# A change to a kernel

A Trainium2 kernel in Tile for eight cores. Each change is traced through the code before it is run; then its result is given, and at the end why.

## The inputs

From the reference program:

~~~python
D_MODEL = 1024
BATCH = 1
SEQ = 256
DEPTH = 2
HEAD_DIM = 64
N_HEADS_A = 4
N_HEADS_B = 6
N_HEADS_C = 6
WIDTH_A = N_HEADS_A * HEAD_DIM
WIDTH_B = N_HEADS_B * HEAD_DIM
WIDTH_C = N_HEADS_C * HEAD_DIM
MIX_WIDTH = WIDTH_A + WIDTH_B + WIDTH_C
DIFF_DIM = HEAD_DIM // 2
ROPE_THETA = 500000.0
ROPE_FRACTION = 4
Q_BLOCK = 128
DILATED_CONFIGS = ((128, 1), (512, 4), (2048, 16))
SW_BLOCK = 64
GRID_W = 64
NA_ROWS_MAX = 8
NA_COLS = 16
D_FF_DENSE = 2816
N_EXPERTS = 8
TOP_K = 2
D_FF_EXPERT = 3584
N_DENSE = (DEPTH + 1) // 2
N_MOE = DEPTH // 2
DEEPNORM_ALPHA = (2 * DEPTH) ** 0.25
DEEPNORM_BETA = (8 * DEPTH) ** -0.25
LN_EPS = 1e-5
NEG = -1e30
kernel_name = 'hybrid_diff_dilated_natten_moe_encoder'
_drawn_inputs = setup_float32
def setup_float32(seed: int = 0) -> dict:
    key = jax.random.key(0)
    ks = jax.random.split(key, 18)
    D = D_MODEL
    f32 = jnp.float32
    def nrm(k, shape, scale):
        return jax.random.normal(k, shape, f32) * scale
    col_scale = np.ones(3 * MIX_WIDTH, np.float32)
    off = 0
    for w in (WIDTH_A, WIDTH_B, WIDTH_C):
        col_scale[off + 2 * w: off + 3 * w] = DEEPNORM_BETA
        off += 3 * w
    return {
        'x': nrm(ks[0], (BATCH, SEQ, D), 1.0),
        'w_in': nrm(ks[1], (DEPTH, D, 3 * MIX_WIDTH), D ** -0.5) * jnp.asarray(col_scale),
        'w_out': nrm(ks[2], (DEPTH, MIX_WIDTH, D), MIX_WIDTH ** -0.5 * DEEPNORM_BETA),
        'beta_mix': 1.0 + nrm(ks[3], (DEPTH, MIX_WIDTH), 0.02),
        'diff_lambda': nrm(ks[4], (DEPTH, 4, DIFF_DIM), 0.1),
        'diff_norm_g': 1.0 + nrm(ks[5], (DEPTH, HEAD_DIM), 0.02),
        'na_rpb': nrm(ks[6], (DEPTH, N_HEADS_C, 2 * NA_ROWS_MAX - 1, 2 * NA_COLS - 1), 0.02),
        'ln1_g': 1.0 + nrm(ks[7], (DEPTH, D), 0.02),
        'ln1_b': nrm(ks[8], (DEPTH, D), 0.02),
        'ln2_g': 1.0 + nrm(ks[9], (DEPTH, D), 0.02),
        'ln2_b': nrm(ks[10], (DEPTH, D), 0.02),
        'ffn_w_gate': nrm(ks[11], (N_DENSE, D, D_FF_DENSE), D ** -0.5),
        'ffn_w_up': nrm(ks[12], (N_DENSE, D, D_FF_DENSE), D ** -0.5),
        'ffn_w_down': nrm(ks[13], (N_DENSE, D_FF_DENSE, D), D_FF_DENSE ** -0.5 * DEEPNORM_BETA),
        'moe_w_router': nrm(ks[14], (N_MOE, D, N_EXPERTS), D ** -0.5),
        'moe_w_gate': nrm(ks[15], (N_MOE, N_EXPERTS, D, D_FF_EXPERT), D ** -0.5),
        'moe_w_up': nrm(ks[16], (N_MOE, N_EXPERTS, D, D_FF_EXPERT), D ** -0.5),
        'moe_w_down': nrm(ks[17], (N_MOE, N_EXPERTS, D_FF_EXPERT, D), D_FF_EXPERT ** -0.5 * DEEPNORM_BETA),
    }
def setup_float32(seed=0):
    import zlib
    import numpy as np
    out = dict(_drawn_inputs(seed))
    spreads = {}
    factors = {'beta_mix': 7.239, 'diff_lambda': 3.895, 'diff_norm_g': 8.0, 'na_rpb': 64.0}
    for name, (base, spread) in spreads.items():
        noise = np.random.default_rng([zlib.crc32(name.encode()), seed]).standard_normal(out[name].shape)
        drawn = base * np.exp(spread * noise) if base else spread * noise
        out[name] = __import__('jax').numpy.asarray(drawn.astype(out[name].dtype))
    for name, factor in factors.items():
        out[name] = (out[name] * factor).astype(out[name].dtype)
    return out
def setup_inputs():
    return {k: jnp.asarray(v).astype(jnp.bfloat16) for k, v in setup_float32(0).items()}
~~~

## The kernel

This version passes the check below. Parts that the changes do not touch are left out, as marked.

~~~python
import math
import numpy as np
import ml_dtypes
import concourse.bass as bass
from concourse import mybir
BF = mybir.dt.bfloat16
F32 = mybir.dt.float32
I32 = mybir.dt.int32
ALU = mybir.AluOpType
AF = mybir.ActivationFunctionType
AX = mybir.AxisListType
ALL = [list(range(8))]
NEG = -1e30
ALPHA = 4 ** 0.25
EPS = 1e-5
GUW = 10752
NMIN = 48
S8 = ("core_a", "core_b", "hbm")
def input_shard_spec():
    return {
        "w_out": (None, S8, None),
        "beta_mix": (None, S8),
        "ffn_w_gate": (None, None, S8),
        "ffn_w_up": (None, None, S8),
        "ffn_w_down": (None, S8, None),
        "moe_w_gate": (None, None, None, S8),
        "moe_w_up": (None, None, None, S8),
        "moe_w_down": (None, None, S8, None),
    }
def _bf(a):
    return np.ascontiguousarray(np.asarray(a, np.float32).astype(ml_dtypes.bfloat16))
def _kind(core):
    return "A" if core < 2 else ("B" if core < 5 else "C")
def _log_table():
    logs = np.log(np.array([1.0, 2.0, 3.0]))
    best = None
    for c in np.linspace(-2, 2, 8001):
        v = (logs + c).astype(np.float32)
        q = v.astype(ml_dtypes.bfloat16).astype(np.float32)
        d = q - v
        err = d.max() - d.min()
        if best is None or err < best[0]:
            best = (err, q)
    return best[1]
# ... lines 45 to 48 left out
    bias = np.zeros((8, 128, 2, 256), np.float32)
# ... lines 50 to 76 left out
        sc = 32 ** -0.5 if kd == "A" else 0.125
# ... lines 78 to 97 left out
    def bits(a):
        return np.ascontiguousarray(a.reshape(8, 128, -1).astype(np.float32)).view(np.uint16)
    tab = np.concatenate([_bf(perm).view(np.uint16), _bf(bias).reshape(8, 128, 512).view(np.uint16), bits(flags), bits(rope)], 2)
    return np.ascontiguousarray(tab).view(np.float32)
def kernel(tc, ins, outs):
    nc = tc.nc
    out = outs[0]
    V, A, G, T = nc.vector, nc.scalar, nc.gpsimd, nc.tensor
# ... lines 106 to 123 left out
    with contextlib.ExitStack() as es:
        cp = es.enter_context(tc.sbuf_pool(name="const", bufs=1))
        sm = es.enter_context(tc.sbuf_pool(name="small", bufs=2))
        mw = es.enter_context(tc.sbuf_pool(name="moew", bufs=1))
        mg = es.enter_context(tc.sbuf_pool(name="moeg", bufs=6))
        pm = es.enter_context(tc.psum_pool(name="pm", bufs=4))
# ... lines 130 to 132 left out
        sp = early.enter_context(tc.sbuf_pool(name="work", bufs=1))
        def after(dma, marker):
            if marker is not None:
                tc.add_manual_dep(dma.ins, marker.ins.name, mybir.DependencyInfo(
                    mybir.DependencyClass.Sync, mybir.DependencyReason.DATA), reason="prefetch")
        def bcast(outt, int_, **kw):
            with tc.collective(replica_groups=ALL, shared_outs=[outt], sems=1) as cc:
                (recv,) = cc.sems
                inc = cc.remote_dma_broadcast_einops(outt, int_, remote_sem=recv, **kw)
                cc.wait_inc(recv, inc, acquire=[outt])
        SPD = nc.sync.dma_start
        pid = nc.sync.partition_id()
# ... lines 145 to 149 left out
        E = [mg.tile([128, GUW], BF, name=f"E{i}", tag="mg") for i in range(2)]
# ... lines 151 to 155 left out
        def load_win(l, j):
            return SPD(wins[l][:, j], ins["w_in"][l].rearrange("(k p) f -> p k f", p=128)[:, :, bass.ds(qoff + j * st, 128)])
        x = ins["x"]
        pidV = nc.vector.partition_id()
        AD = nc.scalar.dma_start
        tiny = cp.tile([128, 1], F32, name="tiny")
        V.memset(tiny[:], 0.0)
        def table(fn, marker=None):
            t_ = sm.tile([128, 1], F32, name="tt")
            a_ = A.activation(t_[:], tiny[:], fn)
            after(a_, marker)
            return a_
        tb0 = table(AF.Exp)
        cb = cp.tile([128, 320], BF, name="cb")
        ident, jrev = cb[:, 0:128], cb[:, 128:256]
        selt = cb[:, 256:320].rearrange("p (c m) -> p c m", c=2)
        xtok = sp.tile([128, 2, 1024], BF, name="xtok", tag="rcv")
# ... lines 173 to 176 left out
        tabf = sp.tile([128, 848], F32, name="tab")
# ... lines 178 to 185 left out
        rpb = [sp.tile([128, 2, 2, 256], BF, name=f"rg{l}") for l in range(2)]
        pidA = nc.scalar.partition_id()
        cheadA = (pidA - 5) * ((pidA + 3) // 8) * 2
        def load_rpb(l, hs, dma=SPD, ch=chead, cs=(0, 1), bs=(0, 1)):
            for h in hs:
                for c in cs:
                    for b in bs:
                        src = bass.AP(rt[0].tensor, (ch + h) * 465 + l * 6 * 465 + (6 - 2 * c + b) * 31 - 48, [[1, 64], [31, 4], [1, 64]])
                        d_ = dma(rpb[l][64 * b:64 * b + 64, h, c, :].rearrange("p (r k) -> p r k", r=4), src)
                        if dma is AD:
                            after(d_, tb0)
            return d_
# ... lines 198 to 200 left out
        dl = cp.tile([128, 2, 128], BF, name="dl")
        AD(dl[:], ins["diff_lambda"].rearrange("l a d -> l (a d)").partition_broadcast(128))
        bet = cp.tile([128, 2], BF, name="bet")
        AD(bet[:], ins["beta_mix"].rearrange("l p -> p l"))
        gn = cp.tile([128, 2], BF, name="gn")
# ... lines 206 to 209 left out
        xres_b = sp.tile([128, 256], BF, name="xres_b")
# ... lines 211 to 213 left out
        selqt = cp.tile([4, 128], BF, name="selqt")
        SPD(selqt[:], d_selq[:, :])
        lnp = sp.tile([4, 4, 2, 256], BF, name="lnp", tag="xa")
        for i, nm in enumerate(("ln1_g", "ln1_b", "ln2_g", "ln2_b")):
            SPD(lnp[:, i], ins[nm].rearrange("l (q f) -> q l f", q=4))
        cf = cp.tile([128, 776], F32, name="cf")
        SPD(cf[:], d_cf[:, :])
        identf, onesb, iota, onesf = cf[:, 0:128], cf[:, 128:256], cf[:, 256:768], cf[:, 768:776]
# ... lines 222 to 224 left out
        def q_(cost, fn):
            pending.append((cost, fn))
        def issue(budget, marker):
            while pending and pending[0][0] <= budget:
                cost, fn = pending.pop(0)
                budget -= cost
                after(fn(), marker)
        def issue_upto(n, marker):
            while pending and not (len(wgus) == n and pending[0][0] == 1.39 and len(pending) % 6 == 0):
                cost, fn = pending.pop(0)
                after(fn(), marker)
        wr = cp.tile([128, 8, 8], BF, name="wr")
        mb = cp.tile([128, 512], BF, name="mb")
        g2b = cp.tile([128, 2, 128], BF, name="g2b")
        upper, ones_b = mb[:, 0:128], mb[:, 128:256]
        aI = mb[:, 256:512].rearrange("p (i m) -> p i m", i=2)
        wdp = mw.tile([128, 4, 1024], BF, name="wdp")
        wgus = []
        def ld_gu(e, nm, o, h):
            if o == 0 and h == 0:
                w = mg.tile([128, GUW], BF, name="wgu", tag="mg")
                wgus.append(w)
            ks = slice(4 * h, 4 * h + 4)
            wv = wgus[e][:, 0:7680].rearrange("p (k f) -> p k f", k=8)
            d_ = SPD(wv[:, ks, o:o + 448], ins[nm][0, e].rearrange("(k p) f -> p k f", p=128)[:, ks])
            if o and h:
                merges.append((e, lambda wv=wv: G.tensor_copy(wv[:, :, 448:512], wv[:, :, 896:960])))
            return d_
        def ld_dn(e, a, n):
            return SPD(wgus[e][:, 7680:10752].rearrange("p (k f) -> p k f", k=3)[:, a:a + n], ins["moe_w_down"][0, e, a * 128:(a + n) * 128, :].rearrange("(k p) f -> p k f", p=128))
        merges = []
        def merge_upto(e, marker):
            while merges and merges[0][0] <= e:
                after(merges.pop(0)[1](), marker)
# ... lines 259 to 278 left out
        zero = cp.tile([128, 128], BF, name="zero")
        zmov = cp.tile([128, 512], BF, name="zmov")
        V.memset(zero[:], 0.0)
        V.memset(zmov[:], 0.0)
        marks = {}
        def warm(n, marker):
            pool_, tg_ = (pm, "m") if marks.get("pb_closed") else (pb, "big")
            wt_ = pool_.tile([128, 512], F32, name="warm", tag=tg_)
            for _ in range(n):
                after(T.matmul(wt_[:], zero[:], zmov[:], start=True, stop=True), marker)
        issue(5.3, None)
        warm(6, None)
        xT = sp.tile([128, 8, 256], BF, name="xT", tag="xc")
        for half in range(2):
            tp = pm.tile([128, 4, 256], BF, name="tp0", tag="m")
            for c in range(2):
                for k in range(4):
                    T.transpose(tp[:, k, c * 128:(c + 1) * 128], xtok[:, c, (half * 4 + k) * 128:(half * 4 + k + 1) * 128], ident)
            V.tensor_copy(xT[:, half * 4:half * 4 + 4, :], tp[:])
        nlam, fvec = [], []
        def make_lam(l):
            li = 0.8 - 0.6 * math.exp(-0.3 * l)
            pr = sm.tile([128, 2, 32], F32, name="pr")
            d4 = dl[:, l, :].rearrange("p (a b d) -> p a b d", a=2, b=2)
            V.tensor_tensor(pr[:], d4[:, :, 0, :], d4[:, :, 1, :], op=ALU.mult)
            ss = sm.tile([128, 2], F32, name="ss")
            V.tensor_reduce(ss[:], pr[:], axis=AX.X, op=ALU.add)
            ee = sm.tile([128, 2], F32, name="ee")
            A.activation(ee[:], ss[:], AF.Exp)
            df = sm.tile([128, 1], F32, name="df")
            V.scalar_tensor_tensor(df[:], ee[:, 1:2], -li, ee[:, 0:1], op0=ALU.add, op1=ALU.subtract)
            nl = cp.tile([128, 1], F32, name=f"nlam{l}")
            V.tensor_tensor(nl[:], df[:], flg[:, 0:1], op=ALU.mult)
            nlam.append(nl)
            t0 = sm.tile([128, 1], F32, name="t0")
            V.tensor_scalar(t0[:], gn[:, l:l + 1], 1.0 - li, -1.0, op0=ALU.mult, op1=ALU.add)
            V.tensor_scalar(t0[:], t0[:], flg[:, 0:1], 1.0, op0=ALU.mult, op1=ALU.add)
            fv = cp.tile([128, 1], F32, name=f"fv{l}")
            V.tensor_tensor(fv[:], t0[:], bet[:, l:l + 1], op=ALU.mult)
            fvec.append(fv)
        lnb = sp.tile([128, 4, 2, 256], BF, name="lnb")
        def make_lnb(mk):
            for i in range(4):
                ps = pm.tile([128, 512], F32, name="ps", tag="m")
                after(T.matmul(ps[:], selqt[:], lnp[:, i].rearrange("p a f -> p (a f)"), start=True, stop=True), mk)
                A.copy(lnb[:, i].rearrange("p a f -> p (a f)"), ps[:])
        mhalf = cp.tile([128, 1], F32, name="mhalf")
        V.memset(mhalf[:], -0.5)
        make_lam(0)
        make_lam(1)
        jrevC = sp.tile([128, 128], BF, name="jrevC")
        V.tensor_scalar(jrevC[:], jrev, flg[:, 2:3], None, op0=ALU.mult)
        def attention(l, mov, stat):
# ... lines 332 to 335 left out
            for i in (1, 0):
                ps = pm.tile([128, 256], F32, name="qk%d" % i, tag="m")
                for k in range(8):
                    mk = T.matmul(ps[:], w[:, i, k, :], mov(k), start=(k == 0), stop=(k == 7))
                    if i == 1 and k == 0:
                        first = mk
                qk.append(ps)
            v_ps = pm.tile([128, 2, 128], F32, name="v_ps", tag="m")
            for j, i in enumerate((1, 0)):
                bf = sp.tile([128, 256], BF, name="qkb%d" % i, tag="qkb%d" % i)
                A.copy(bf[:], qk[j][:])
                t1 = sp.tile([128, 256], F32, name="t1", tag="t1%d" % i)
                V.tensor_tensor(t1[:], qk[j][:], rope[:, 0, :], op=ALU.mult)
                rp = pm.tile([128, 256], F32, name="rp", tag="m")
                T.matmul(rp[:], perm, bf[:], start=True, stop=True)
                t2 = sp.tile([128, 256], F32, name="t2", tag="t2%d" % i)
                V.tensor_tensor(t2[:], rp[:], rope[:, 1, :], op=ALU.mult)
                r = sp.tile([128, 256], BF, name="qkr%d" % i, tag="qkr%d" % i)
                V.tensor_tensor(r[:], t1[:], t2[:], op=ALU.add)
                qkr.append(r)
            kr, qr = qkr
            for c in range(2):
                for k in range(8):
                    T.matmul(v_ps[:, c, :], stat(k, c), w[:, 2, k, :], start=(k == 0), stop=(k == 7))
            v_sb = sp.tile([128, 2, 128], BF, name="v_sb", tag="v_sb")
            qm = sp.tile([128, 2, 2, 256], BF, name="qm", tag="qm")
            for m in range(2):
                V.tensor_scalar(qm[:, 0, m, :], qr[:], flg[:, 3 + m:4 + m], None, op0=ALU.mult)
            for m in range(2):
                A.activation(qm[:, 1, m, :], qr[:], AF.Copy, scale=flg[:, 5 + m:6 + m])
            A.copy(v_sb[:], v_ps[:])
            p_sb = [sp.tile([128, 2, 2, 256], BF, name="p_sb%d" % h, tag="p_sb%d" % h) for h in range(2)]
            sums = [sm.tile([128, 2, 2], F32, name="sums%d" % h) for h in range(2)]
            rs = sm.tile([128, 2, 2], F32, name="rs")
            coef = sm.tile([128, 2, 2], F32, name="coef")
            nmx = [[sm.tile([128, 2], F32, name="nmx%d%d" % (h, m)) for m in range(2)] for h in range(2)]
            s0c = [sm.tile([128, 2], F32, name="s0c%d" % h) for h in range(2)]
            pc = sp.tile([128, 2, 2, 256], BF, name="pc", tag="pc")
            pT = sp.tile([128, 2, 2, 256], BF, name="pT", tag="pT")
            ssq = [sm.tile([128, 2], F32, name="ssq%d" % h) for h in range(2)]
            bas = sm.tile([128, 2, 2], F32, name="bas")
            fac = [sm.tile([128, 2], F32, name="fac%d" % h) for h in range(2)]
            osq = sp.tile([128, 2, 64], F32, name="osq", tag="osq")
            on = sp.tile([128, 2, 2, 64], BF, name="on", tag="on")
            ms_ = tc.manual_schedule(engines={mybir.EngineType.DVE, mybir.EngineType.Activation})
            ms_.__enter__()
            for h in range(2):
                for m in range(2):
                    s_ps = pb.tile([128, 2, 256], F32, name="s_ps", tag="big")
                    for c in range(2):
                        T.matmul(s_ps[:, c, :], jrev, cbias[:, c, :], start=True, stop=False)
                        T.matmul(s_ps[:, c, :], jrevC[:], rpb[l][:, h, c, :], start=False, stop=False)
                        s_last = T.matmul(s_ps[:, c, :], qm[:, h, m, c * 128:(c + 1) * 128], kr[:], start=False, stop=True)
                    V.tensor_reduce(nmx[h][m][:], s_ps[:], axis=AX.X, op=ALU.max, negate=True)
                    for c in range(2):
                        exp_i = A.activation(p_sb[h][:, m, c, :], s_ps[:, c, :], AF.Exp, bias=nmx[h][m][:, c:c + 1], accum_out=sums[h][:, m, c:c + 1])
            o_l = []
            def scale_o(h):
                V.tensor_tensor(on[:, :, h, :], o_l[h][:], fac[h][:].rearrange("p (c o) -> p c o", o=1).to_broadcast([128, 2, 64]), op=ALU.mult)
            pts = [None, None]
            def mix(h):
                V.reciprocal(rs[:, h], sums[h][:, 1])
                V.scalar_tensor_tensor(coef[:, h], sums[h][:, 0], nlam[l][:], rs[:, h], op0=ALU.mult, op1=ALU.mult)
                pts[h] = pm.tile([128, 2, 256], BF, name="pt_ps", tag="m")
                for c in range(2):
                    V.scalar_tensor_tensor(pc[:, h, c, :], p_sb[h][:, 1, c, :], coef[:, h, c:c + 1], p_sb[h][:, 0, c, :], op0=ALU.mult, op1=ALU.add)
                    for kc in range(2):
                        T.transpose(pts[h][:, kc, c * 128:(c + 1) * 128], pc[:, h, c, kc * 128:(kc + 1) * 128], ident)
            def weigh(h):
                V.tensor_copy(pT[:, h], pts[h][:])
                o_ps = pm.tile([128, 2, 64], F32, name="o_ps", tag="m")
                o_l.append(o_ps)
                for c in range(2):
                    for kc in range(2):
                        mko = T.matmul(o_ps[:, c, :], pT[:, h, kc, c * 128:(c + 1) * 128], v_sb[:, kc, 64 * h:64 * h + 64], start=(kc == 0), stop=(kc == 1))
                for c in range(2):
                    A.activation(osq[:, c, :], o_ps[:, c, :], AF.Square, accum_out=ssq[h][:, c:c + 1])
                return mko
            def norm(h):
                V.scalar_tensor_tensor(bas[:, h], ssq[h][:], flg[:, 8:9], s0c[h][:], op0=ALU.mult, op1=ALU.add)
                G.tensor_tensor(fac[h][:], bas[:, h], mhalf[:].to_broadcast([128, 2]), op=ALU.pow)
            def den2(h):
                V.scalar_tensor_tensor(s0c[h][:], sums[h][:, 0], flg[:, 1:2], sums[h][:, 0], op0=ALU.mult, op1=ALU.mult)
            warm(4, s_last)
            mix(0)
            den2(0)
            mk0 = weigh(0)
            warm(2, mk0)
            mix(1)
            den2(1)
            norm(0)
            mk1 = weigh(1)
            scale_o(0)
            warm(6, mk1)
            norm(1)
            scale_o(1)
            ot_ps = pm.tile([128, 256], BF, name="ot_ps", tag="m")
            for c in range(2):
                T.transpose(ot_ps[:, c * 128:(c + 1) * 128], on[:, c].rearrange("p h d -> p (h d)"), ident)
            oT = sp.tile([128, 256], BF, name="oT", tag="oT")
            V.tensor_scalar(oT[:], ot_ps[:], fvec[l][:], None, op0=ALU.mult)
            ms_.__exit__(None, None, None)
            return first, lambda c, hf, ps: T.matmul(ps, oT[:, c::2], w_out[:, hf * 512:(hf + 1) * 512], start=True, stop=True)
        def rs_ln(proj, xres, gi, nm, npre, pool=None):
            src = sp.tile([128, 2, 1024], BF, name="src", tag="src")
            for hf in range(2):
                for c in range(2):
                    ps = pm.tile([128, 512], F32, name="part", tag="m")
                    proj(c, hf, ps[:])
                    mk = (V.tensor_copy if c == 0 else A.copy)(src[:, c, hf * 512:(hf + 1) * 512], ps[:])
            issue(npre, mk)
            warm(6 if nm != "a" else 2, mk)
            if nm == "a":
                make_lnb(mk)
            if nm == "c":
                router_bias(mk)
            rcv = sp.tile([128, 2, 1024], BF, name="rcv" + nm, tag="rcv")
            bcast(rcv[:], src[:], rearrange="R (S t) c f -> S (R t) c f")
            stp = pm.tile([128, 2], F32, name="stp", tag="m")
            T.matmul(stp[:], onesb, flg[:, 11:13], start=True, stop=False)
            y = pm.tile([128, 256], F32, name="y", tag="m")
            for q in range(4):
                for c in range(2):
                    mky = T.matmul(y[32 * q:32 * q + 32, :], selt[:, c, :], rcv[:, c, 256 * q:256 * q + 256], start=(c == 0), stop=(c == 1))
            marks["src"] = mk
            warm(2, mky)
            z = sp.tile([128, 256], F32, name="z", tag="z")
            st2 = sm.tile([128, 2], F32, name="st2")
            V.scalar_tensor_tensor(z[:], xres[:], ALPHA, y[:], op0=ALU.mult, op1=ALU.add, accum_out=st2[:, 0:1])
            junk = sp.tile([128, 256], F32, name="junk", tag="zg")
            A.activation(junk[:], z[:], AF.Square, accum_out=st2[:, 1:2])
            T.matmul(stp[:], onesb, st2[:], start=False, stop=True)
            var = sm.tile([128, 1], F32, name="var")
            mean = sm.tile([128, 2], F32, name="mean")
            mk = V.tensor_copy(mean[:], stp[:])
            if nm != "c":
                warm(3, mk)
            V.scalar_tensor_tensor(var[:], mean[:, 0:1], mean[:, 0:1], mean[:, 1:2], op0=ALU.mult, op1=ALU.subtract, reverse1=True)
            rstd = sm.tile([128, 1], F32, name="rstd" + nm)
            G.tensor_tensor(rstd[:], var[:], mhalf[:], op=ALU.pow)
            g_, b_ = lnb[:, 2 * (gi % 2), gi // 2, :], lnb[:, 2 * (gi % 2) + 1, gi // 2, :]
            zg = sp.tile([128, 256], F32, name="zg", tag="zg")
            V.scalar_tensor_tensor(zg[:], z[:], mean[:, 0:1], g_, op0=ALU.subtract, op1=ALU.mult)
            xb = (pool or sp).tile([128, 256], BF, name="xb", tag="xb")
            V.scalar_tensor_tensor(xb[:], zg[:], rstd[:], b_, op0=ALU.mult, op1=ALU.add)
            def residual():
                xn = (pool or sp).tile([128, 256], F32, name="xn" + nm, tag="xn" + nm)
                V.scalar_tensor_tensor(xn[:], zg[:], rstd[:], b_, op0=ALU.mult, op1=ALU.add)
                return xn
            if nm == "c":
                return xb, zg, rstd
            return xb, residual
        wrf = cp.tile([128, 8, 8], F32, name="wrf")
        lgb = cp.tile([32, 8], F32, name="lgb")
        def router_bias(mk):
            after(G.tensor_copy(wrf[:], wr[:]), mk)
            bt_ps = pm.tile([128, 2, 128], BF, name="bt_ps", tag="m")
            for j in range(2):
                after(T.transpose(bt_ps[:, j, :], lnb[:, 1, 1, j * 128:(j + 1) * 128], ident), mk)
            bT = sp.tile([128, 2, 128], BF, name="bT", tag="junk2")
            A.copy(bT[:], bt_ps[:])
            lb = pm.tile([32, 8], F32, name="lb", tag="m")
            for k in range(8):
                q, j = k // 2, k % 2
                T.matmul(lb[:], bT[:, j, 32 * q:32 * q + 32], wr[:, k, :], start=(k == 0), stop=(k == 7))
            A.copy(lgb[:], lb[:])
        def gather_T(xb, nm, need_stat, npre):
            tp = pm.tile([128, 2, 128], BF, name="tp", tag="m")
            for j in range(2):
                T.transpose(tp[:, j, :], xb[:, j * 128:(j + 1) * 128], ident)
            xs = sp.tile([128, 256], BF, name="xs", tag="xs")
            mk = V.tensor_copy(xs[:].rearrange("p (q j t) -> p j q t", q=4, j=2), tp[:].rearrange("p j (q t) -> p j q t", q=4))
            issue(npre, mk)
            warm(7, mk)
            xa = sp.tile([128, 8, 256], BF, name="xa" + nm, tag="xa")
            bcast(xa[:], xs[:], repeat="R p f -> S p R f")
            mov = lambda k: xa[:, :, k * 32:(k + 1) * 32]
            if not need_stat:
                return mov, None
            xc = sp.tile([128, 8, 256], BF, name="xc" + nm, tag="xc")
            xav = xa[:].rearrange("p r (k t) -> p k r t", k=8)
            for i in range(4):
                (A.copy if i == 3 else V.tensor_copy)(xc[:, 2 * i:2 * i + 2, :].rearrange("p k (r t) -> p k r t", r=8), xav[:, 2 * i:2 * i + 2])
            stat = lambda k, c: xc[:, k, c * 128:(c + 1) * 128]
            return mov, stat
        _, proj = attention(0, lambda k: xT[:, k, :], lambda k, c: xT[:, k, c * 128:(c + 1) * 128])
        xres0 = sp.tile([128, 256], F32, name="xres0", tag="xres0")
        G.tensor_copy(xres0[:], xres_b[:])
        xb, res = rs_ln(proj, xres0, 0, "a", 4.5)
        mov, _ = gather_T(xb, "a", False, 11.4)
        xn = res()
        hF = sp.tile([128, 3, 256], BF, name="hF")
        for fc in range(3):
            n = 128 if fc < 2 else 96
            hp = pm.tile([128, 2, 256], F32, name="hp", tag="m")
            for i, wt in enumerate((wgF, wuF)):
                for k in range(8):
                    T.matmul(hp[0:n, i, :], wt[:, k, fc * 128:fc * 128 + n], mov(k), start=(k == 0), stop=(k == 7))
            th = sp.tile([128, 256], F32, name="th", tag=("z", "th1")[fc % 2])
            lastsilu = A.activation(th[0:n, :], hp[0:n, 0, :], AF.Silu)
            V.tensor_tensor(hF[0:n, fc, :], th[0:n, :], hp[0:n, 1, :], op=ALU.mult)
        table(AF.Exp, lastsilu)
        def proj_ffn(c, hf, ps):
            for fc in range(3):
                n = 128 if fc < 2 else 96
                T.matmul(ps, hF[0:n, fc, c::2], wdF[0:n, fc, hf * 512:(hf + 1) * 512], start=(fc == 0), stop=(fc == 2))
        xb, res = rs_ln(proj_ffn, xn, 1, "b", 5.0)
        mov, stat = gather_T(xb, "b", True, 18.5)
        xn = res()
        _, proj = attention(1, mov, stat)
        xb, zgc, rstdc = rs_ln(proj, xn, 2, "c", 4.0, mw)
        tf_ps = pm.tile([128, 2, 128], F32, name="tf_ps", tag="m")
        for j in range(2):
            T.transpose(tf_ps[:, j, :], zgc[:, j * 128:(j + 1) * 128], identf)
        xnT = mw.tile([128, 2, 128], F32, name="xnT")
        mk = A.copy(xnT[:], tf_ps[:])
        xt1 = mw.tile([128, 2, 1024], BF, name="xt1")
        with tc.collective(replica_groups=ALL, shared_outs=[xt1[:]], sems=1) as cc:
            (recv,) = cc.sems
            inc = 0
            for q in range(4):
                inc += cc.remote_dma_broadcast_einops(xt1[:, :, 256 * q:256 * q + 256], xb[32 * q:32 * q + 32, :], remote_sem=recv, repeat="R (t c) f -> S (R t) c f", sizes={"c": 2})
            cc.wait_inc(recv, inc, acquire=[xt1[:]])
        early.close()
        pbs.close()
        marks["pb_closed"] = True
        pg = es.enter_context(tc.psum_pool(name="pg", bufs=1))
        sp = es.enter_context(tc.sbuf_pool(name="moe", bufs=1))
        lg = pm.tile([32, 8], F32, name="lg", tag="m")
# ... lines 565 to 567 left out
        lgs = sm.tile([32, 8], F32, name="lgs")
        mk = V.scalar_tensor_tensor(lgs[:], lg[:], rstdc[0:32, :], lgb[:], op0=ALU.mult, op1=ALU.add)
        GU = []
        for i in range(4):
            t = pg.tile([128, 2, 256], F32, name=f"gu{i}")
            z_i = T.matmul(t[:].rearrange("p a f -> p (a f)"), zero[:], mb[:], start=True, stop=True)
            after(z_i, mk)
            GU.append(t)
        warm(3, mk)
        cl = cp.tile([128, 2, 8], F32, name="cl")
        bcast(cl[:], lgs[:], repeat="R (t c) f -> S (R t) c f", sizes={"c": 2})
        m8 = sm.tile([128, 2, 8], F32, name="m8")
        M = sm.tile([128, 2, 8], BF, name="M")
        for c in range(2):
            V.max(m8[:, c, :], cl[:, c, :])
        for c in range(2):
            mk = V.tensor_scalar(M[:, c, :], cl[:, c, :], m8[:, c, 1:2], None, op0=ALU.is_ge)
        issue_upto(6, mk)
        Mc = sm.tile([128, 8], F32, name="Mc")
        V.tensor_tensor(Mc[:], M[:, 0, :], M[:, 1, :], op=ALU.add)
        Eb = sm.tile([128, 16], BF, name="Eb")
        V.memset(Eb[:], 0.0)
        V.tensor_tensor_scan(Eb[:, 1:9], onesf[:, 0:8], Mc[:], 0.0, op0=ALU.mult, op1=ALU.add)
        pos = pm.tile([128, 2, 8], F32, name="pos", tag="m")
        cnt = pm.tile([128, 16], F32, name="cnt", tag="m")
        T.matmul(cnt[:, 0:9], ones_b, Eb[:, 0:9], start=True, stop=True)
        T.matmul(pos[:].rearrange("p c e -> p (c e)"), upper, M[:].rearrange("p c e -> p (c e)"), start=True, stop=False)
        T.matmul(pos[:, 0, :], ones_b, Eb[:, 0:8], start=False, stop=False)
        T.matmul(pos[:, 1, :], ones_b, Eb[:, 0:8], start=False, stop=False)
        T.matmul(pos[:, 1, :], ones_b, M[:, 0, :], start=False, stop=True)
        pm1 = sm.tile([128, 2, 8], F32, name="pm1")
        mkp = V.scalar_tensor_tensor(pm1[:], pos[:], 1.0, M[:], op0=ALU.add, op1=ALU.mult)
        warm(6, mkp)
        ph = sm.tile([128, 2], F32, name="ph")
        V.tensor_reduce(ph[:], pm1[:], axis=AX.X, op=ALU.max)
        pl = sm.tile([128, 2], F32, name="pl")
        V.tensor_reduce(pl[:], pm1[:], axis=AX.X, op=ALU.add)
        V.tensor_tensor(pl[:], pl[:], ph[:], op=ALU.subtract)
        P = sp.tile([128, 2, 512], BF, name="P", tag="obP")
        P2 = sp.tile([128, 2, 512], BF, name="P2")
        for sh in range(2):
            hs = slice(sh * 256, sh * 256 + 256)
            for c in range(2):
                V.tensor_scalar(P2[:, c, hs], iota[:, hs], pl[:, c:c + 1], None, op0=ALU.is_equal)
                marks["P%d" % sh] = V.scalar_tensor_tensor(P[:, c, hs], iota[:, hs], ph[:, c:c + 1], P2[:, c, hs], op0=ALU.is_equal, op1=ALU.add)
        cs = sm.tile([1, 16], F32, name="cs")
        after(V.tensor_copy(cs[:, 0:9], cnt[0:1, 0:9]), marks["P0"])
        ci = sp.tile([1, 16], I32, name="ci")
        V.tensor_scalar(ci[:, 0:8], cs[:, 0:8], 0.0, 512.0, op0=ALU.max, op1=ALU.min)
        V.tensor_tensor(cs[:, 0:8], cs[:, 1:9], cs[:, 0:8], op=ALU.subtract)
        V.tensor_scalar(ci[:, 8:16], cs[:, 0:8], float(NMIN), 256.0, op0=ALU.max, op1=ALU.min)
        xgp = sp.tile([128, 8, 768], BF, name="xgp", tag="xgp")
        after(G.memset(xgp[:, :, 512:768], 0.0), mkp)
        for sh in range(2):
            for kp in range(4):
                gp = pm.tile([128, 2, 256], F32, name="gp", tag="m")
                for kk in range(2):
                    k = 2 * kp + kk
                    for c in range(2):
                        T.matmul(gp[:, kk, :], xt1[:, c, k * 128:(k + 1) * 128], P[:, c, sh * 256:sh * 256 + 256], start=(c == 0), stop=(c == 1))
                xg_last = (V.tensor_copy if kp % 2 == 0 else A.copy)(xgp[:, 2 * kp:2 * kp + 2, sh * 256:sh * 256 + 256], gp[:])
        merge_upto(4, mkp)
        nm1 = sm.tile([128, 2], F32, name="nm1")
        after(V.tensor_scalar(nm1[:], m8[:, :, 0], -1.0, None, op0=ALU.mult), marks["P1"])
        ca = sm.tile([128, 2, 8], F32, name="ca")
        for c in range(2):
            ex_i = A.activation(ca[:, c, :], cl[:, c, :], AF.Exp, bias=nm1[:, c:c + 1])
        table(AF.Silu, ex_i)
        V.tensor_tensor(ca[:], ca[:], M[:], op=ALU.mult)
        gh = sm.tile([128, 2], F32, name="gh")
        den = sm.tile([128, 2], F32, name="den")
        gj = sm.tile([128, 8], F32, name="gj")
        for c in range(2):
            V.scalar_tensor_tensor(gj[:], pm1[:, c, :], ph[:, c:c + 1], ca[:, c, :], op0=ALU.is_equal, op1=ALU.mult, accum_out=gh[:, c:c + 1])
        V.tensor_reduce(den[:], ca[:], axis=AX.X, op=ALU.add)
        V.reciprocal(den[:], den[:])
        V.tensor_tensor(gh[:], gh[:], den[:], op=ALU.mult)
        ghb = sp.tile([128, 2, 2], BF, name="ghb")
        V.tensor_copy(ghb[:, :, 0], gh[:])
        V.tensor_scalar(ghb[:, :, 1], gh[:], -2.0, 1.0, op0=ALU.mult, op1=ALU.add)
        PGT = sp.tile([128, 4, 2, 128], BF, name="PGT")
        gs = sp.tile([128, 4], F32, name="gs")
        xt1v = xt1[:, :, bass.ds(pidV * 128, 128)]
        xr = cp.tile([128, 2, 128], F32, name="xr")
        after(V.tensor_scalar(xr[:], xt1v, ALPHA, None, op0=ALU.mult), xg_last)
        def regs(ap, eng, lo, hi):
            return nc.values_load_multi_w_load_instructions(
                ap, engines=[eng], min_val=lo, max_val=hi,
                skip_runtime_bounds_check_because="clamped to this range on the vector engine")[1]
        ET = mybir.EngineType
        nP = regs(ci[0:1, 8:16], ET.PE, 1, 256)
        oA = regs(ci[0:1, 0:8], ET.Activation, 0, 512)
        oV = regs(ci[0:1, 0:8], ET.DVE, 0, 512)
        oG = regs(ci[0:1, 0:8], ET.Pool, 0, 512)
        ypk = sp.tile([128, 8, 768], BF, name="ypk")
        h_all = [sp.tile([128, 4, 256], BF, name=f"h{i}") for i in range(2)]
        for i in range(2):
            after(G.memset(h_all[i][64 - 64 * i:128 - 64 * i, 3, :], 0.0), mkp)
        xgc = []
        yp_last = [None]
        def gate_up(e):
            merge_upto(e, None)
            w = wgus[e]
            if e == 0:
                xg = xgp
            else:
                xg = sp.tile([128, 8, 256], BF, name="xgs", tag="xgs%d" % (e % 3))
                if e <= 2:
                    V.tensor_copy(xg[:], xgp[:, :, bass.ds(oV[e], 256)])
                else:
                    xgc.append(G.tensor_copy(xg[:], xgp[:, :, bass.ds(oG[e], 256)]))
            r = nc.tensor.shape_register(e)
            nc.tensor.move_shape([r], [[(1, nP[e])]])
            h = h_all[e % 2]
            lo = slice(0, 64) if e % 2 == 0 else slice(64, 128)
            for pr in range(2):
                gt, us = GU[2 * pr], GU[2 * pr + 1]
                if pr == 0:
                    parts = ((gt, 0, 0), (gt, 1, 128), (us, 0, 512), (us, 1, 640))
                else:
                    parts = ((gt, 1, 384), (gt, 0, 256), (us, 0, 768))
                for t, j, s0 in parts:
                    for k in range(8):
                        T.matmul(t[:, j, :].shape_from_register(r), w[:, k * 960 + s0:k * 960 + s0 + 128], xg[:, k, 0:256].shape_from_register(r), start=(k == 0), stop=(k == 7))
                sg = sp.tile([128, 2, 256], F32, name="sg", tag="sg%d" % pr)
                if pr == 0:
                    A.activation(sg[:], gt[:, 0:2, :], AF.Silu)
                    V.tensor_tensor(h[:, 0:2, :], sg[:], us[:], op=ALU.mult)
                else:
                    A.activation(sg[64:128, 1, :], gt[0:64, 1, :], AF.Silu)
                    A.activation(sg[:, 0, :], gt[:, 0, :], AF.Silu)
                    V.tensor_tensor(h[lo, 3, :], sg[64:128, 1, :], gt[64:128, 1, :], op=ALU.mult)
                    V.tensor_tensor(h[:, 2, :], sg[:, 0, :], us[:, 0, :], op=ALU.mult)
            return r
        def down(e, r):
            w = wgus[e]
            h = h_all[e % 2]
            for hf in range(2):
                for d2 in range(2):
                    yp = Y[2 * hf + d2]
                    for dd in range(2):
                        d = hf * 4 + 2 * d2 + dd
                        for fc in range(4):
                            lw = w[:, 7680 + fc * 1024 + d * 128:7680 + fc * 1024 + (d + 1) * 128] if fc < 3 else wdp[:, e // 2, d * 128:(d + 1) * 128]
                            yp_last[0] = T.matmul(yp[:, dd, :].shape_from_register(r), lw, h[:, fc, :].shape_from_register(r), start=(fc == 0), stop=(fc == 3))
                    o = oA[e] if hf == 0 else oV[e]
                    (A.copy if hf == 0 else V.tensor_copy)(ypk[:, 4 * hf + 2 * d2:4 * hf + 2 * d2 + 2, bass.ds(o, 256)], yp[:])
        Y = []
        pgt_ps = pm.tile([128, 4, 2, 128], BF, name="pgt_ps", tag="m")
        gs_ps = pm.tile([128, 4], F32, name="gs_ps", tag="m")
        for sc in range(4):
            ss_ = slice(sc * 128, sc * 128 + 128)
            for c in range(2):
                T.transpose(pgt_ps[:, sc, c, :], P[:, c, ss_], ident)
            for c in range(2):
                T.matmul(gs_ps[:, sc:sc + 1], P[:, c, ss_], ghb[:, c, 0:1], start=(c == 0), stop=False)
                T.matmul(gs_ps[:, sc:sc + 1], P2[:, c, ss_], ghb[:, c, 1:2], start=False, stop=(c == 1))
        A.copy(PGT[:], pgt_ps[:])
        A.copy(gs[:], gs_ps[:])
        for i in range(4):
            t = pm.tile([128, 2, 256], F32, name="yacc", tag="m")
            T.matmul(t[:].rearrange("p a f -> p (a f)"), zero[:], mb[:], start=True, stop=True)
            Y.append(t)
        prev = None
        for e in range(8):
            r = gate_up(e)
            if prev is not None:
                down(*prev)
            prev = (e, r)
            if e >= 1:
                issue_upto(min(e + 6, 8), None)
                merge_upto(e + 1, None)
        down(*prev)
        rya = [sp.tile([128, 8, 256], BF, name=f"rya{i}", tag=("xgs0", "xgs1")[i]) for i in range(2)]
        with tc.collective(replica_groups=ALL, shared_outs=[rya[0][:], rya[1][:]], sems=2) as cc:
            incs = [cc.remote_dma_broadcast_einops(rya[i][:], ypk[:, :, 256 * i:256 * i + 256], remote_sem=cc.sems[i], rearrange="R p S f -> S p R f") for i in range(2)]
            for i in range(2):
                cc.wait_inc(cc.sems[i], incs[i], acquire=[rya[i][:]])
        warm(10, yp_last[0])
        ys = sp.tile([128, 4, 128], BF, name="ys")
        for i in range(2):
            acc = pm.tile([128, 2, 128], F32, name="acc", tag="m")
            for j in range(2):
                for R in range(8):
                    T.matmul(acc[:, j, :], rya[i][:, R, j * 128:(j + 1) * 128], ident, start=(R == 0), stop=(R == 7))
            for j in range(2):
                if j == 0:
                    V.tensor_scalar(ys[:, 2 * i + j, :], acc[:, j, :], gs[:, 2 * i + j:2 * i + j + 1], None, op0=ALU.mult)
                else:
                    A.activation(ys[:, 2 * i + j, :], acc[:, j, :], AF.Copy, scale=gs[:, 2 * i + j:2 * i + j + 1])
        f_ps = [pm.tile([128, 128], F32, name="f_ps", tag="m") for _ in range(2)]
        zf = sp.tile([128, 2, 128], F32, name="zf")
        zq = sp.tile([128, 2, 128], F32, name="zq")
        stf = sp.tile([128, 2, 2], F32, name="stf")
        for c in range(2):
            for sc in range(4):
                T.matmul(f_ps[c][:], PGT[:, sc, c, :], ys[:, sc, :], start=(sc == 0), stop=(sc == 3))
            V.scalar_tensor_tensor(zf[:, c, :], xr[:, c, :], 1.0, f_ps[c][:], op0=ALU.mult, op1=ALU.add, accum_out=stf[:, 0, c:c + 1])
            A.activation(zq[:, c, :], zf[:, c, :], AF.Square, accum_out=stf[:, 1, c:c + 1])
        sta = sp.tile([128, 8, 4], F32, name="sta")
        bcast(sta[:], stf[:].rearrange("p a c -> p (a c)"), repeat="R p f -> S p R f")
        sts = sp.tile([128, 4], F32, name="sts")
        V.tensor_reduce(sts[:], sta[:].rearrange("p r f -> p f r"), axis=AX.X, op=ALU.add)
        V.tensor_scalar(sts[:], sts[:], 1.0 / 1024, None, op0=ALU.mult)
        m2 = sp.tile([128, 2], F32, name="m2")
        V.tensor_tensor(m2[:], sts[:, 0:2], sts[:, 0:2], op=ALU.mult)
        V.scalar_tensor_tensor(m2[:], sts[:, 2:4], EPS, m2[:], op0=ALU.add, op1=ALU.subtract)
        rstd = sp.tile([128, 2], F32, name="frstd")
        G.tensor_tensor(rstd[:], m2[:], mhalf[:].to_broadcast([128, 2]), op=ALU.pow)
        fs = sp.tile([128, 2, 128], BF, name="fs")
        for c in range(2):
            V.scalar_tensor_tensor(zq[:, c, :], zf[:, c, :], sts[:, c:c + 1], g2b[:, 0, :], op0=ALU.subtract, op1=ALU.mult)
        for c in range(2):
            V.scalar_tensor_tensor(fs[:, c, :], zq[:, c, :], rstd[:, c:c + 1], g2b[:, 1, :], op0=ALU.mult, op1=ALU.add)
        fa = sp.tile([128, 2, 8, 128], BF, name="fa", tag="xgs2")
        with tc.collective(replica_groups=ALL, shared_outs=[fa[:, 0], fa[:, 1]], sems=2) as cc:
            incs = [cc.remote_dma_broadcast_einops(fa[:, c], fs[:, c], remote_sem=cc.sems[c], repeat="R p f -> S p R f") for c in range(2)]
            for c in range(2):
                cc.wait_inc(cc.sems[c], incs[c], acquire=[fa[:, c]])
        ot = out[0].rearrange("(n c) d -> n c d", c=2)
        for c in range(2):
            SPD(ot[:, c, :], fa[:, c].rearrange("p r f -> p (r f)"))
~~~

## The check

Each version is built for the chip and then run in the instruction-level simulator with its race detector on. The run must end, and the outputs must be finite and agree with the reference within bounds. A version can fail by a data race, a semaphore race, a deadlock, NaN or inf, wrong values, a read of memory that it has not written, or a refusal by the build. The simulator fills memory that was never written with NaN and refuses most reads of bytes that still belong to an earlier tile. Tile gives a tile its slot at its first write; tiles of one tag take their slots in the order in which the code first writes them, while other ready work may be reordered; a deadlock over slots is found when the kernel is built. The race detector takes semaphore waits and drains, with what follows from them, as order. Queue order serves between TensorE's matmuls and transposes, except in the row-tile case below; on another engine it does not order a compute instruction's write after an earlier compute instruction's read, whatever the distance. It also counts as data races, when nothing orders them, two engines on one PSUM bank and 32-partition quadrant, reads included; two matmuls from different row tiles of one tiling mode into one bank and quadrant; and two Pool instructions in which different Q7 cores both read or both write the same 16 partitions, the cores being counted from each operand's start partition. A wait on an engine's compute instruction covers its earlier compute instructions. Most reads of SBUF or PSUM bytes last written under another tensor's name are refused, padding included.

## Change 1, to the kernel above

~~~diff
--- before.py
+++ after.py
@@ -444,11 +444,12 @@
                     proj(c, hf, ps[:])
                     mk = (V.tensor_copy if c == 0 else A.copy)(src[:, c, hf * 512:(hf + 1) * 512], ps[:])
             issue(npre, mk)
-            warm(6 if nm != "a" else 2, mk)
+            if nm == "c":
+                router_bias(mk)
+            else:
+                warm(6 if nm != "a" else 2, mk)
             if nm == "a":
                 make_lnb(mk)
-            if nm == "c":
-                router_bias(mk)
             rcv = sp.tile([128, 2, 1024], BF, name="rcv" + nm, tag="rcv")
             bcast(rcv[:], src[:], rearrange="R (S t) c f -> S (R t) c f")
             stp = pm.tile([128, 2], F32, name="stp", tag="m")
@@ -494,11 +495,13 @@
                 after(T.transpose(bt_ps[:, j, :], lnb[:, 1, 1, j * 128:(j + 1) * 128], ident), mk)
             bT = sp.tile([128, 2, 128], BF, name="bT", tag="junk2")
             A.copy(bT[:], bt_ps[:])
+            warm(3, mk)
             lb = pm.tile([32, 8], F32, name="lb", tag="m")
             for k in range(8):
                 q, j = k // 2, k % 2
                 T.matmul(lb[:], bT[:, j, 32 * q:32 * q + 32], wr[:, k, :], start=(k == 0), stop=(k == 7))
             A.copy(lgb[:], lb[:])
+            warm(2, mk)
         def gather_T(xb, nm, need_stat, npre):
             tp = pm.tile([128, 2, 128], BF, name="tp", tag="m")
             for j in range(2):
@@ -587,7 +590,13 @@
         V.tensor_tensor(Mc[:], M[:, 0, :], M[:, 1, :], op=ALU.add)
         Eb = sm.tile([128, 16], BF, name="Eb")
         V.memset(Eb[:], 0.0)
-        V.tensor_tensor_scan(Eb[:, 1:9], onesf[:, 0:8], Mc[:], 0.0, op0=ALU.mult, op1=ALU.add)
+        eb_i = V.tensor_tensor_scan(Eb[:, 1:9], onesf[:, 0:8], Mc[:], 0.0, op0=ALU.mult, op1=ALU.add)
+        nm1 = sm.tile([128, 2], F32, name="nm1")
+        after(V.tensor_scalar(nm1[:], m8[:, :, 0], -1.0, None, op0=ALU.mult), eb_i)
+        ca = sm.tile([128, 2, 8], F32, name="ca")
+        for c in range(2):
+            ex_i = A.activation(ca[:, c, :], cl[:, c, :], AF.Exp, bias=nm1[:, c:c + 1])
+        table(AF.Silu, ex_i)
         pos = pm.tile([128, 2, 8], F32, name="pos", tag="m")
         cnt = pm.tile([128, 16], F32, name="cnt", tag="m")
         T.matmul(cnt[:, 0:9], ones_b, Eb[:, 0:9], start=True, stop=True)
@@ -627,13 +636,7 @@
                         T.matmul(gp[:, kk, :], xt1[:, c, k * 128:(k + 1) * 128], P[:, c, sh * 256:sh * 256 + 256], start=(c == 0), stop=(c == 1))
                 xg_last = (V.tensor_copy if kp % 2 == 0 else A.copy)(xgp[:, 2 * kp:2 * kp + 2, sh * 256:sh * 256 + 256], gp[:])
         merge_upto(4, mkp)
-        nm1 = sm.tile([128, 2], F32, name="nm1")
-        after(V.tensor_scalar(nm1[:], m8[:, :, 0], -1.0, None, op0=ALU.mult), marks["P1"])
-        ca = sm.tile([128, 2, 8], F32, name="ca")
-        for c in range(2):
-            ex_i = A.activation(ca[:, c, :], cl[:, c, :], AF.Exp, bias=nm1[:, c:c + 1])
-        table(AF.Silu, ex_i)
-        V.tensor_tensor(ca[:], ca[:], M[:], op=ALU.mult)
+        after(V.tensor_tensor(ca[:], ca[:], M[:], op=ALU.mult), marks["P1"])
         gh = sm.tile([128, 2], F32, name="gh")
         den = sm.tile([128, 2], F32, name="den")
         gj = sm.tile([128, 8], F32, name="gj")
@@ -712,28 +715,28 @@
                             yp_last[0] = T.matmul(yp[:, dd, :].shape_from_register(r), lw, h[:, fc, :].shape_from_register(r), start=(fc == 0), stop=(fc == 3))
                     o = oA[e] if hf == 0 else oV[e]
                     (A.copy if hf == 0 else V.tensor_copy)(ypk[:, 4 * hf + 2 * d2:4 * hf + 2 * d2 + 2, bass.ds(o, 256)], yp[:])
-        Y = []
-        pgt_ps = pm.tile([128, 4, 2, 128], BF, name="pgt_ps", tag="m")
-        gs_ps = pm.tile([128, 4], F32, name="gs_ps", tag="m")
-        for sc in range(4):
-            ss_ = slice(sc * 128, sc * 128 + 128)
-            for c in range(2):
-                T.transpose(pgt_ps[:, sc, c, :], P[:, c, ss_], ident)
-            for c in range(2):
-                T.matmul(gs_ps[:, sc:sc + 1], P[:, c, ss_], ghb[:, c, 0:1], start=(c == 0), stop=False)
-                T.matmul(gs_ps[:, sc:sc + 1], P2[:, c, ss_], ghb[:, c, 1:2], start=False, stop=(c == 1))
-        A.copy(PGT[:], pgt_ps[:])
-        A.copy(gs[:], gs_ps[:])
-        for i in range(4):
-            t = pm.tile([128, 2, 256], F32, name="yacc", tag="m")
-            T.matmul(t[:].rearrange("p a f -> p (a f)"), zero[:], mb[:], start=True, stop=True)
-            Y.append(t)
         prev = None
         for e in range(8):
             r = gate_up(e)
+            if e == 0:
+                pgt_ps = pm.tile([128, 4, 2, 128], BF, name="pgt_ps", tag="m")
+                gs_ps = pm.tile([128, 4], F32, name="gs_ps", tag="m")
+                for sc in range(4):
+                    ss_ = slice(sc * 128, sc * 128 + 128)
+                    for c in range(2):
+                        T.transpose(pgt_ps[:, sc, c, :], P[:, c, ss_], ident)
+                    for c in range(2):
+                        T.matmul(gs_ps[:, sc:sc + 1], P[:, c, ss_], ghb[:, c, 0:1], start=(c == 0), stop=False)
+                        T.matmul(gs_ps[:, sc:sc + 1], P2[:, c, ss_], ghb[:, c, 1:2], start=False, stop=(c == 1))
+                A.copy(PGT[:], pgt_ps[:])
+                A.copy(gs[:], gs_ps[:])
+                Y = [pm.tile([128, 2, 256], F32, name="yacc", tag="m") for _ in range(4)]
             if prev is not None:
                 down(*prev)
             prev = (e, r)
+            if e == 0:
+                down(*prev)
+                prev = None
             if e >= 1:
                 issue_upto(min(e + 6, 8), None)
                 merge_upto(e + 1, None)
~~~

### Trace

1. The diff, hunk by hunk.
 - `rs_ln`: for "c", `router_bias(mk)` replaces `warm(6, mk)`. "a" and "b" keep their counts. The PSUM tag is "big" of `pb`.
 - `router_bias`: adds `warm(3, mk)` between the `bT` copy and `lb`, and `warm(2, mk)` after the `lgb` copy.
 - Routing: `nm1` (now after `eb_i`), `ca`, the two Exp activations and `table(AF.Silu, ex_i)` move up before `pos`. `ca*M` stays lower down and gains a dependency on `marks["P1"]`.
 - Expert loop: the `pgt_ps`/`gs_ps` block moves behind `gate_up(0)`. The four `yacc` tiles of tag "m" are now only allocated, and the matmul that wrote each whole tile is removed. `down(0)` runs in trip 0.

2. Does `router_bias` meet unready data when called earlier? It reads `lnb[:, 1, 1]`, made by `make_lnb` in the "a" call, then `wr`, loaded earlier. Its `mk` is the last `src` copy, the same marker as before. Nothing it reads is written by the removed `warm(6)`. Closed.

3. Do the two added `warm` calls endanger a slot or bank? During "c", `marks["pb_closed"]` is unset, since it is set after `pbs.close()`, so `warm` takes tag "big" in `pb`. The added matmuls write `[128, 512]` F32, which is 2048 bytes, one bank, and nothing reads it. `lb` and `bt_ps` sit in `pm` in other banks. The last "big" users before them are the `s_ps` tiles and warm tiles of attention 1; the `s_ps` readers are the reductions and Exp activations that precede `mix`, so those slots can be released without help from anything later. The new waits point backwards only. Closed.

4. Are `nm1` and `ca` legal so early? `nm1` reads `m8[:, :, 0]`, written by the two `V.max`. The Exp reads `cl`, received by the broadcast, and `nm1`. `after(..., eb_i)` points back to an earlier VectorE instruction. `ca` is written in halves c=0 and c=1, then multiplied in place on VectorE; a ScalarE-to-VectorE dependency on one tile is one Tile tracks. `marks["P1"]` is set in the `sh` loop before the moved multiply is reached. Closed.

5. Does `table(AF.Silu)` leave a needed Exp behind it? The Exps of `ca` come before it through `ex_i`. Between it and `gate_up(0)` ScalarE does the odd `xgp` copies, and copy is in every set by the Trainium skill's page on ScalarE. The "tt" tag has two slots, and each `t_` is written once and never read, so the third tile can reuse the first slot. Closed.

6. The loop by hand. Trip e=0: `gate_up(0)`, the transpose block, `Y = [...]`, then `prev` is None, `down(0, r)`, `prev = None`. Trip 1: `gate_up(1)`, no down, `prev=(1,r)`. Trip 2: `gate_up(2)`, `down(1)`. Trip 7: `gate_up(7)`, `down(6)`; after the loop `down(7)`. Each expert is done once and in order, so the overlapping windows of `ypk` at `oA[e]`/`oV[e]` are still overwritten by the later expert. `Y` is bound before `down` first reads it. Closed.

7. Can slots of tag "m" deadlock? `pm` has 4 buffers. `pgt_ps` and `gs_ps` take two at their first writes; `Y[0]`, `Y[1]` can take the others; `Y[2]`, `Y[3]` need the first two released by `A.copy(PGT)` and `A.copy(gs)`. Those wait on `P`, `P2` and `ghb`, all computed from routing, not from Y. ScalarE issues them before the `down(0)` copies. No cycle appears. `gate_up` uses the GU tiles of `pg`, not "m". Closed.

8. Who writes a Y tile before it is read in full? The writer in `down(0)` is `T.matmul(yp[:, dd, :].shape_from_register(r), lw, h[:, fc, :].shape_from_register(r), ...)`. The register is set by `nc.tensor.move_shape([r], [[(1, nP[e])]])`. `nP[0]` is `ci[0, 8]`, the token count of expert 0, clamped by `float(NMIN), 256.0`. There are 256 tokens with two choices each, 512 pairs over 8 experts, so 64 on average. With nP[0]=64 the matmuls write `yp[:, 0, 0:64]` and `yp[:, 1, 0:64]`; columns 64 to 255 of both halves are untouched.

9. The reader is `(A.copy if hf == 0 else V.tensor_copy)(ypk[..., bass.ds(o, 256)], yp[:])`. It has no register shape: it reads `[128, 2, 256]`, all 512 words per partition. With 64 columns written, 384 of those words were not written under `yacc`.

10. Does another line still cover them? In the old code `T.matmul(t[:].rearrange("p a f -> p (a f)"), zero[:], mb[:], start=True, stop=True)` wrote all 512 columns of each Y tile. The diff deletes it and adds no fill; the new list only calls `pm.tile`. The slot's previous occupants are `gp` tiles, or `pgt_ps`/`gs_ps`, so the unwritten words carry bytes of an earlier tile. `start=True` clears written-bits over the bank, not data, as the Trainium skill's PSUM page states, so the matmul itself fills nothing past nP[0].

11. Could the count be 256, which would cover everything? That needs every token to choose expert 0; with random `moe_w_router` and inputs about a quarter do. Later experts do not help, since the copy in `down(0)` comes first. By contrast the GU tiles, of which `A.activation(sg[:], gt[:, 0:2, :], AF.Silu)` reads `GU[0]` whole, keep their zero matmul.

12. Would the stale values alter the answer if allowed? The window tail of each expert is overwritten by the next, and after expert 7 the tail begins at slot 512, beyond `rya`'s 0:512. Wrong values are therefore not the leading outcome; the read itself is the fault.

13. Weighing: hunks one to three close, and the reordered loop and slots close. The uncovered read in `down(0)` occurs on every schedule, at the first `A.copy` from `Y[0]`. The forecast is a refused read of PSUM bytes that still belong to an earlier tile.

Verdict before the run: it reads memory that it has not written, or goes out of bounds (chance of passing: 4 in 100).

### Result

The version read memory that it had not written, or went out of bounds.

~~~text
concourse.bass_interp.WorkerFailure: Worker process crashed during simulation: 1 (exit code 1), 2 (exit code 1), 3 (exit code 1), 4 (exit code 1), 5 (exit code 1), 6 (exit code 1), 7 (exit code 1), 8 (exit code 1)
Worker 1 raised RuntimeError: Attempt to read data for psum tensor yacc_1343 (id: 100) accessed memory that's potentially conflicting with
- pgt_ps_1313 (line 722, id: 96)
(The other workers' errors are in this exception's `raised`, and on stderr.)
~~~

## Why change 1 failed

Another version passed the same check. Against the failing version (the hunks that bear on the fault; 2 others are left out):

~~~diff
--- before.py
+++ after.py
@@ -627,14 +627,17 @@
         V.tensor_scalar(ci[:, 8:16], cs[:, 0:8], float(NMIN), 256.0, op0=ALU.max, op1=ALU.min)
         xgp = sp.tile([128, 8, 768], BF, name="xgp", tag="xgp")
         after(G.memset(xgp[:, :, 512:768], 0.0), mkp)
-        for sh in range(2):
-            for kp in range(4):
-                gp = pm.tile([128, 2, 256], F32, name="gp", tag="m")
+        Y = [pm.tile([128, 2, 256], F32, name="yacc", tag="m") for _ in range(4)]
+        def gather(sh, kps):
+            for kp in kps:
+                gp = Y[kp]
                 for kk in range(2):
                     k = 2 * kp + kk
                     for c in range(2):
                         T.matmul(gp[:, kk, :], xt1[:, c, k * 128:(k + 1) * 128], P[:, c, sh * 256:sh * 256 + 256], start=(c == 0), stop=(c == 1))
-                xg_last = (V.tensor_copy if kp % 2 == 0 else A.copy)(xgp[:, 2 * kp:2 * kp + 2, sh * 256:sh * 256 + 256], gp[:])
+                marks["xg"] = (V.tensor_copy if kp % 2 == 0 else A.copy)(xgp[:, 2 * kp:2 * kp + 2, sh * 256:sh * 256 + 256], gp[:])
+        gather(0, range(4))
+        gather(1, range(2))
         merge_upto(4, mkp)
         after(V.tensor_tensor(ca[:], ca[:], M[:], op=ALU.mult), marks["P1"])
         gh = sm.tile([128, 2], F32, name="gh")
@@ -719,18 +722,7 @@
         for e in range(8):
             r = gate_up(e)
             if e == 0:
-                pgt_ps = pm.tile([128, 4, 2, 128], BF, name="pgt_ps", tag="m")
-                gs_ps = pm.tile([128, 4], F32, name="gs_ps", tag="m")
-                for sc in range(4):
-                    ss_ = slice(sc * 128, sc * 128 + 128)
-                    for c in range(2):
-                        T.transpose(pgt_ps[:, sc, c, :], P[:, c, ss_], ident)
-                    for c in range(2):
-                        T.matmul(gs_ps[:, sc:sc + 1], P[:, c, ss_], ghb[:, c, 0:1], start=(c == 0), stop=False)
-                        T.matmul(gs_ps[:, sc:sc + 1], P2[:, c, ss_], ghb[:, c, 1:2], start=False, stop=(c == 1))
-                A.copy(PGT[:], pgt_ps[:])
-                A.copy(gs[:], gs_ps[:])
-                Y = [pm.tile([128, 2, 256], F32, name="yacc", tag="m") for _ in range(4)]
+                gather(1, range(2, 4))
             if prev is not None:
                 down(*prev)
             prev = (e, r)
~~~

In `down(0)` each output tile is written only under the register shape: `T.matmul(yp[:, dd, :].shape_from_register(r), ...)`, whose count is `nP[0]`. It is then read whole by `(A.copy if hf == 0 else V.tensor_copy)(ypk[...], yp[:])`. With, for example, 64 tokens, 128 of 512 words per partition are written and 384 are not.

The change deleted the zero matmul that had written all 512 words of every `yacc` tile; that line protected the same two lines in the first kernel. After it, a `yacc` tile takes the bank that `pgt_ps` filled (4 × 2 × 128 bf16, 2048 bytes), so its tail still belongs to `pgt_ps`. The deciding rule comes from the message: such a read is refused.

The repair creates `Y` before the gather. `gather(0, range(4))` writes both 256-column halves of all four tiles under `yacc`'s name, and the `pgt_ps` block no longer precedes `Y`. The tail is still leftover data, now the tile's own, so the repair satisfies the ownership check and does not zero anything.

By the code the stale words reach no output. Each expert's window in `ypk` overwrites the previous tail, the last tail starts at 512, and only 0 to 511 are sent. The failing version was not run on a chip.

The trace in hindsight. Steps 8 to 10 decided it: partial write, whole read, deleted fill. The counts hold: 128 words written, 384 unwritten, at the example of 64 tokens.

Step 13 places the failure "at the first `A.copy` from `Y[0]`". The message gives `yacc_1343` without an index, and step 7's own slot order would put `Y[0]` over a `gp` tile, while the message names `pgt_ps`; which of the four tiles failed is unclear. Step 10 had named `gp`, `pgt_ps` and `gs_ps` as possible occupants, and for the refused read the message names `pgt_ps`.

Step 12's argument that the stale tails never reach the result fits the repaired version, which also leaves non-zero tails and passes. The trace named no second fault.

To carry over. When a change drops a fill of a reused PSUM tile, compare the width that register-shaped matmuls write with the width that the evacuating copy reads, and name who wrote the remainder under that tile's name.
